# A change to a kernel

A Trainium2 kernel in Tile for eight cores. Each change is traced through the code before it is run; then its result is given, and at the end why.

## The inputs

From the reference program:

~~~python
D_MODEL = 1024
BATCH = 1
SEQ = 256
DEPTH = 1
GRID_W = 64
CTX_LEN = 256
HEAD_DIM = 64
RWKV_WIDTH = D_MODEL
RWKV_HEADS = RWKV_WIDTH // HEAD_DIM
DECAY_LORA = 64
ICLR_LORA = 64
GATE_LORA = 128
GN_EPS = 64e-5
NORM_EPS = 1e-12
CONV_WIDTH = D_MODEL
CONV_GROUPS = CONV_WIDTH // HEAD_DIM
CONV_K = 3
N_EXPERTS = 32
TOP_K = 4
D_FF = D_MODEL
SWIGLU_LIMIT = 7.0
SWIGLU_ALPHA = 1.702
MOE_BLOCK = 256
RMS_EPS = 1e-6
K_OFF = 0
V_OFF = K_OFF + RWKV_WIDTH
DECAY_OFF = V_OFF + RWKV_WIDTH
ICLR_OFF = DECAY_OFF + 2 * DECAY_LORA
STATE_COLS = ICLR_OFF + 2 * ICLR_LORA
R_OFF = STATE_COLS
GLORA_OFF = R_OFF + RWKV_WIDTH
SHIFT_COLS = GLORA_OFF + GATE_LORA
CONV_OFF = SHIFT_COLS
GATE_OFF = CONV_OFF + 3 * CONV_WIDTH
N_IN = GATE_OFF + 2 * D_MODEL
kernel_name = 'hybrid_rwkv7_shortconv_moe_diffusion_block'
~~~

The reference program's inputs, by name, type and shape, before any split over the cores:

~~~text
x: bfloat16 [1, 256, 1024]
c: bfloat16 [1, 1024]
ctx: bfloat16 [1, 256, 1024]
c_ctx: bfloat16 [1024]
w_ada: bfloat16 [1, 1024, 6144]
b_ada: bfloat16 [1, 6144]
norm_pre_mix: bfloat16 [1, 1024]
norm_post_mix: bfloat16 [1, 1024]
norm_pre_ffn: bfloat16 [1, 1024]
norm_post_ffn: bfloat16 [1, 1024]
w_in: bfloat16 [1, 1024, 8576]
mu_shift: bfloat16 [1, 3456]
w0: bfloat16 [1, 2, 1024]
w_decay_up: bfloat16 [1, 2, 64, 1024]
a0: bfloat16 [1, 2, 1024]
w_iclr_up: bfloat16 [1, 2, 64, 1024]
k_k: bfloat16 [1, 1024]
k_a: bfloat16 [1, 1024]
r_k: bfloat16 [1, 16, 64]
w_gate_up: bfloat16 [1, 128, 1024]
ln_x_w: bfloat16 [1, 1024]
ln_x_b: bfloat16 [1, 1024]
conv_w: bfloat16 [1, 3, 1024]
w_out: bfloat16 [1, 1024, 1024]
w_router: bfloat16 [1, 1024, 32]
b_router: bfloat16 [1, 32]
w_exp_in: bfloat16 [1, 32, 1024, 2048]
b_exp_in: bfloat16 [1, 32, 2048]
w_exp_out: bfloat16 [1, 32, 1024, 1024]
b_exp_out: bfloat16 [1, 32, 1024]
~~~

## The kernel

This version passes the check below. Parts that the changes do not touch are left out, as marked.

~~~python
import contextlib
import math
import numpy as np
import concourse.bass as bass
import concourse.tile as tile
from concourse import mybir
BF = mybir.dt.bfloat16
F16 = mybir.dt.float16
F32 = mybir.dt.float32
OP = mybir.AluOpType
AF = mybir.ActivationFunctionType
GROUPS = [list(range(8))]
CEXP = 0.5 * math.exp(-0.5)
LN16 = math.log(16.0)
LN32 = math.log(32.0)
NSLOT = 128
NPRE = 10
NPRE2 = 8
def input_shard_spec():
    a = ("core_a", "core_b", "hbm")
    return {
        "w_ada": (None, None, a), "b_ada": (None, a),
        "w_decay_up": (None, None, None, a), "w_iclr_up": (None, None, None, a),
        "w0": (None, None, a), "a0": (None, None, a),
        "k_k": (None, a), "k_a": (None, a), "r_k": (None, a, None),
        "w_gate_up": (None, None, a), "ln_x_w": (None, a), "ln_x_b": (None, a),
        "conv_w": (None, None, a), "w_out": (None, a, None),
        "w_exp_in": (None, a, None, None), "b_exp_in": (None, a, None),
        "w_exp_out": (None, a, None, None), "b_exp_out": (None, a, None),
    }
# ... lines 31 to 47 left out
def _sel_table():
    t = np.zeros((128, 8), np.float32)
    p = np.arange(128)
    for j in range(4):
        t[:, j] = p % 4 == j
    t[:, 4] = p % 2 == 0
    t[:, 5] = p % 2 == 1
    t[:, 6] = p < 64
    t[:, 7] = p >= 64
    return t
def kernel(tc, ins, outs):
    nc = tc.nc
    V, S, G, T, SY = nc.vector, nc.scalar, nc.gpsimd, nc.tensor, nc.sync
# ... lines 61 to 65 left out
    def cost(eng, o, fast=False):
        if not hasattr(o, "shape"):
            o = o.ap
        n = 1
        for v in o.shape[1:]:
            n *= v
        load[eng] += 0.04 + n * 0.00086 if eng == "S" else 0.06 + n * (0.0006 if fast else 0.00105)
    def tt(eng, o, a, b, op):
        if eng is V:
            cost("V", o, True)
        return eng.tensor_tensor(out=o, in0=a, in1=b, op=op)
    def ts(eng, o, a, s1, op0, s2=None, op1=None):
        if eng is V:
            cost("V", o, True)
        if op1 is None:
            return eng.tensor_scalar(out=o, in0=a, scalar1=s1, scalar2=None, op0=op0)
        return eng.tensor_scalar(out=o, in0=a, scalar1=s1, scalar2=s2, op0=op0, op1=op1)
    def stt(o, a, s, b, op0, op1):
        cost("V", o)
        return V.scalar_tensor_tensor(out=o, in0=a, scalar=s, in1=b, op0=op0, op1=op1)
    def act(o, i, f, **k):
        cost("S", o)
        return S.activation(o, i, f, **k)
    def mm(o, l, r, start=True, stop=True, **k):
        return T.matmul(o, l, r, start=start, stop=stop, **k)
    def evac(o, i, scale=None, eng=None):
        n = 1
        for v in o.shape[1:]:
            n *= v
        if eng == "S" or eng is None and load["S"] + n * 0.00086 <= load["V"] + n * 0.00105:
            cost("S", o)
            return S.activation(o, i, AF.Copy) if scale is None else act(o, i, AF.Copy, scale=scale)
        cost("V", o)
        return V.tensor_copy(o, i) if scale is None else V.tensor_scalar(out=o, in0=i, scalar1=scale, scalar2=None, op0=OP.mult)
    def after(a, b):
        tc.add_manual_dep(a.ins, b.ins.name, mybir.DependencyInfo(mybir.DependencyClass.NoSync, mybir.DependencyReason.DATA), reason="issue order")
    def rebalance():
        load["V"] = load["S"] = 0.0
    w1 = ins["w_exp_in"][0]
    w2 = ins["w_exp_out"][0]
    with tc.tile_pool(name="glob", bufs=1) as gp, tc.tile_pool(name="wexp", bufs=NPRE) as wp, contextlib.ExitStack() as octx:
        cst = gp.tile([128, 20, 128], F16, name="cst")
        ident = cst[:, C_ID, :]
        x2T = gp.tile([128, 8, 32], F32, name="x2T")
        g2n = gp.tile([128, 8], F32, name="g2n")
        h2all = gp.tile([128, 2, 1024], F16, name="h2all")
        gall = gp.tile([128, 2, 4], F32, name="gall")
        wchunks = {}
        def wsrc(e, part):
            if part < 4:
                fo = 1024 * (part % 2) + 512 * (part // 2)
                return w1[e, :, fo:fo + 512] if isinstance(e, int) else w1[e, :, fo:fo + 512].rearrange("o k f -> (o k) f")
            fo = 512 * (part - 4)
            return w2[e, :, fo:fo + 512] if isinstance(e, int) else w2[e, :, fo:fo + 512].rearrange("o k f -> (o k) f")
        def load_chunk(e, part, wp_=None):
            t = (wp_ or wp).tile([128, 8, 512], BF, name="wc", tag="wc")
            SY.dma_start(t[:], wsrc(e, part).rearrange("(k p) f -> p k f", p=128))
            wchunks[e, part] = t
        with contextlib.ExitStack() as mctx:
            mp = mctx.enter_context(tc.tile_pool(name="mix", bufs=1))
            pp = mctx.enter_context(tc.tile_pool(name="psm", bufs=8, space=bass.MemoryType.PSUM))
            mgc = tc.tile_pool(name="mixg", bufs=1, side="right")
            mgp = mgc.__enter__()
            mwc = tc.tile_pool(name="mixw", bufs=1)
            mw_ = mwc.__enter__()
            mac = tc.tile_pool(name="mixa", bufs=1)
            ma = mac.__enter__()
            def bank(dt=F32):
                return pp.tile([128, 512 if dt == F32 else 1024], dt, name="bk", tag="bk")
            prm = mp.tile([128, 128], BF, name="prm")
            rows = {}
            nrow = [0]
            def prow(key, ap, n, eng):
                rows[key] = nrow[0]
                eng.dma_start(prm[nrow[0]:nrow[0] + n, :], ap)
                nrow[0] += n
# ... lines 142 to 145 left out
            wada = ma.tile([128, 8, 768], BF, name="wada", tag="big")
            xt = ma.tile([128, 4, 1024], BF, name="xt")
            xo = mp.tile([32, 1024], BF, name="xo")
            sel = mp.tile([128, 8], F32, name="sel")
            def load_ada(q):
                SY.dma_start(wada[:, 4 * q:4 * q + 4, :],
                             ins["w_ada"][0, 512 * q:512 * q + 512, :].rearrange("(k p) f -> p k f", p=128))
# ... lines 153 to 158 left out
            CC = nrow[0]
# ... lines 160 to 173 left out
            CA = nrow[0]
            wz = {}
            wv = ins["w_in"][0].rearrange("(k p) f -> p k f", p=128)
            wdu = ma.tile([128, 128], BF, name="wdu")
            wiu = ma.tile([128, 128], BF, name="wiu")
            wgu = ma.tile([128, 128], BF, name="wgu")
            def load_z(nm):
                _, off, sh = [b for b in blocks if b[0] == nm][0]
                w = 256 if nm == "lwa" else 128
                t = wz[nm] if nm in wz else (mgp if nm in ("gc", "xin", "ga", "gbr", "gb") else ma).tile([128, 8, w], BF, name="wz_" + nm)
                SY.dma_start(t[:], wv[:, :, bass.ds(off + pid * 128, 128)] if sh else wv[:, :, off:off + w])
                wz[nm] = t
            load_z("k")
            idb = mp.tile([128, 128], BF, name="idb")
            V.tensor_copy(idb[:], ident)
            pc = mp.tile([128, 128], F32, name="pc")
            def col(key, k=0, n=1):
                return pc[:, rows[key] + k:rows[key] + k + n]
            def pcols(a, b):
                pt = bank(BF)
                T.transpose(pt[:, :b], prm[:b, :], idb[:b, :b])
                V.tensor_copy(pc[:, a:b], pt[:, a:b])
            pcols(0, CC)
            sil = ma.tile([128, 8, 2], F16, name="sil")
            tnh = ma.tile([128, 16], F32, name="tnh")
# ... lines 199 to 205 left out
            modm = ma.tile([128, 6, 2], F32, name="modm")
            ts(V, modm[:], psm[:, :12].rearrange("p (i s) -> p i s", s=2), 0.5, OP.mult)
            tt(V, modm[:], modm[:], col("bada", 0, 6).unsqueeze(2).to_broadcast([128, 6, 2]), OP.add)
            moda = gp.tile([128, 8, 12], F32, name="moda")
# ... lines 210 to 213 left out
            gate_t = ma.tile([128, 8, 256], BF, name="wz_lwa")
# ... lines 215 to 232 left out
            NR = nrow[0]
            for c in range(2):
                SY.dma_start(xo[16 * c:16 * c + 16, :], ins["x"][0, bass.ds(pid * 16 + 128 * c, 16), :])
            wo = mp.tile([128, 1024], BF, name="wo")
            SY.dma_start(wo[:], ins["w_out"][0])
            wr = mp.tile([128, 8, 32], BF, name="wr")
            G.dma_start(wr[:], ins["w_router"][0].rearrange("(k p) e -> p k e", p=128))
            br = mp.tile([1, 32], BF, name="br")
# ... lines 241 to 244 left out
            gs = mp.tile([128, 8, 2], F32, name="gs")
            for s_ in range(2):
                gs_inst = stt(gs[:, :, s_], mall[:, 8:16, s_], 1.0, col("npm", 0, 8), OP.add, OP.mult)
            nhalf = mp.tile([128, 8], F32, name="nhalf")
            V.memset(nhalf[:], -0.5)
            ss = mp.tile([128, 4], F32, name="ss")
            junk = ma.tile([128, 1024], F16, name="junk")
            rst = mp.tile([128, 4], F32, name="rst")
            dg = ma.tile([128, 4, 128], F16, name="dg")
            bx = ma.tile([128, 2, 6], F32, name="bx")
            ba = ma.tile([128, 2], F32, name="ba")
# ... lines 256 to 270 left out
            hTx = mgp.tile([128, 8, 256], F16, name="hTx")
            hTc = ma.tile([128, 8, 256], F16, name="hTc")
# ... lines 273 to 278 left out
            def zblock(nm, n, w0=0):
                ps = bank()
                sk = dict(skip_group_check=True)
                for k in range(8):
                    if n == 512:
                        mm(ps[:, :256], wz[nm][:, k, w0:w0 + 128], hTc[:, k, :], k == 0, False, **sk)
                    mm(ps[:, n - 256:n], wz[nm][:, k, w0:w0 + 128], hTx[:, k, :], k == 0 and n == 256, k == 7, **sk)
                return ps
            Dm = {}
            def shift_mats(nm, eng):
                n = 256 if nm in ("r", "lg") else 512
                D = ma.tile([128, 7, 128], F16, name="D_" + nm)
                msc = ma.tile([128, 7], F32, name="msc_" + nm)
# ... lines 292 to 303 left out
            def zraw(nm, n, w0=0, key=None):
                ps = zblock(nm, n, w0)
                z16 = ma.tile([128, 512], F16, name="z16", tag="z16", bufs=3)
                evac(z16[:, :n], ps[:, :n])
                return z16, n, key or nm
            def shift(zz):
                z16, n, nm = zz
                D = Dm[nm]
# ... lines 312 to 325 left out
            hw0 = mp.tile([128, 4], F32, name="hw0")
            ts(V, hw0[:, 0:2], col("w0", 0, 2), 0.5, OP.mult)
            ts(V, hw0[:, 2:4], col("a0", 0, 2), 0.5, OP.mult)
            cka = mp.tile([128, 1], F32, name="cka")
            ts(V, cka[:], col("k_a"), -1.0, OP.mult, 2.0, OP.add)
            bls = mp.tile([128, 2], F32, name="bls")
            V.memset(bls[:, 0:1], -LN16)
            V.memset(bls[:, 1:2], -LN32)
            b16 = mp.tile([128, 1], F32, name="b16")
            V.memset(b16[:], LN16)
            smask = ma.tile([128, 512], F32, name="smask")
# ... lines 337 to 339 left out
            for d in range(2):
                dl = ma.tile([128, 16], F32, name=f"dl{d}")
# ... lines 342 to 344 left out
            k16 = mw_.tile([128, 512], F16, name="k16")
            v16 = mw_.tile([128, 512], F16, name="v16")
            r16 = mw_.tile([128, 256], F16, name="r16")
            la16 = ma.tile([128, 512], F16, name="la16")
            tl16 = ma.tile([128, 512], F16, name="tl16")
            sg16 = ma.tile([128, 256], F16, name="sg16")
            sel2 = sel[:, 6:8]
            scr = ma.tile([128, 6, 512], F32, name="scr", tag="big")
            ep = mp.tile([128, 2, 16], F32, name="ep")
            At, Bt, Kt, Rt, kd2, ex, tas = [], [], [], [], [], [], []
            dcs = {}
            def decay_a(d):
# ... lines 357 to 361 left out
                C = scr[:, 2 + d, :]
# ... lines 363 to 365 left out
                mc = ma.tile([128, 16], F32, name=f"mc{d}")
                lc = ma.tile([128, 16], F32, name=f"lc{d}")
# ... lines 368 to 381 left out
            def decay_b(d):
                C, Dx = dcs[d]
                eA = ma.tile([128, 512], F16, name=f"eA{d}")
                eB = ma.tile([128, 512], F16, name=f"eB{d}")
                eR = ma.tile([128, 256], F16, name=f"eR{d}")
# ... lines 387 to 396 left out
            def iclr(d):
                pa = bank()
                mm(pa[:], wiu[64 * d:64 * d + 64, :], la16[64 * d:64 * d + 64, :])
                ta = ma.tile([128, 512], F16, name=f"ta{d}")
                act(ta[:], pa[:], AF.Tanh, scale=0.5, bias=hw0[:, 2 + d:3 + d])
                kd = mw_.tile([128, 512], F16, name=f"kd{d}")
                act(kd[:], ta[:], AF.Identity, scale=col("k_a"), bias=cka[:])
                tt(V, kd[:], kd[:], k16[:], OP.mult)
                tas.append(ta)
                kd2.append(kd)
# ... lines 407 to 414 left out
            ksq = ma.tile([128, 512], F32, name="ksq")
            act(ksq[:], psk[:], AF.Square, scale=col("k_k"))
            evac(k16[:], psk[:], eng="S")
            kq = ma.tile([128, 512], F16, name="kq")
# ... lines 419 to 424 left out
            kn = mw_.tile([128, 8], F32, name="kn")
# ... lines 426 to 435 left out
            kne = ma.tile([128, 8, 64], F16, name="kne")
# ... lines 437 to 440 left out
            kk16 = mw_.tile([128, 512], F16, name="kk16")
# ... lines 442 to 444 left out
            for d in range(2):
                eA, eB, eR = ex[d]
                at = mw_.tile([128, 512], F16, name=f"at{d}")
                bt = mw_.tile([128, 512], F16, name=f"bt{d}")
                kt = mw_.tile([128, 512], F16, name=f"kt{d}")
                rt = mw_.tile([128, 256], F16, name=f"rt{d}")
# ... lines 451 to 461 left out
            g1n = mp.tile([128, 8], F32, name="g1n")
            tt(V, g1n[:], mall[:, 16:24, 0], col("npo", 0, 8), OP.mult)
            gs2 = mp.tile([128, 8], F32, name="gs2")
# ... lines 465 to 470 left out
            gg = mw_.tile([128, 256], F16, name="gg")
            evac(gg[:], psg[:, :256], eng="S")
            for nm in ("gc", "xin", "gb", "ga", "gbr"):
                raw[nm] = mw_.tile([128, 256], F16, name="raw_" + nm)
            def gate_block(nm):
                psl = zblock(nm, 256)
                if nm in ("ga", "gbr"):
                    act(raw[nm][:], psl[:, :256], AF.Tanh, scale=0.5)
                else:
                    evac(raw[nm][:], psl[:, :256], eng="S")
            epsc = gp.tile([128, 2], F32, name="epsc")
            G.memset(epsc[:, 0:1], 1e-6)
            G.memset(epsc[:, 1:2], 64e-5 / 256)
            dum = gp.tile([128, 2], F32, name="dum")
# ... lines 485 to 491 left out
            cv = mw_.tile([128, 256], F16, name="cv")
            bvl = raw["ga"]
            rb = raw["xin"]
            rkc = mp.tile([128, 1], F32, name="rkc")
            def branch_a():
                u16 = raw["gc"]
                tt(V, u16[:], u16[:], raw["xin"][:], OP.mult)
                ts(V, cv[:], u16[:], col("conv", 1), OP.mult)
                stt(cv[:, 1:], u16[:, :255], col("conv", 0), cv[:, 1:], OP.mult, OP.add)
            def branch_b():
                u16 = raw["gc"]
                stt(cv[:, :255], u16[:, 1:], col("conv", 2), cv[:, :255], OP.mult, OP.add)
                tt(V, cv[:], raw["gb"][:], cv[:], OP.mult)
                stt(cv[:], raw["gbr"][:], 1.0, cv[:], OP.add, OP.mult)
            def branch_c():
                stt(gg[:], raw["ga"][:], 1.0, gg[:], OP.add, OP.mult)
                ts(V, rkc[:], col("r_k"), 0.25, OP.mult)
                tt(V, rb[:], kd2[0][:, 256:], kd2[1][:, 256:], OP.add)
                stt(rb[:], rb[:], rkc[:], r16[:], OP.mult, OP.mult)
            def branch_d():
                psb = bank()
                mm(psb[:, :256], cst[:, C_BLK, :], rb[:])
                tt(V, bvl[:], psb[:, :256], v16[:, 256:], OP.mult)
                stt(bvl[:], bvl[:], col("ln_x_b"), gg[:], OP.add, OP.mult)
                tt(V, cv[:], cv[:], bvl[:], OP.add)
                ts(V, gg[:], gg[:], col("ln_x_w"), OP.mult)
            mac.__exit__(None, None, None)
            mkc = tc.tile_pool(name="mixk", bufs=1, reuse_waits="tile")
            mk_ = mkc.__enter__()
            mbc = tc.tile_pool(name="mixb", bufs=1, reuse_waits="tile")
            mb_ = mbc.__enter__()
            RHS = mk_.tile([128, 2, 2, 4, 128], F16, name="RHS")
            Btok = mk_.tile([128, 2, 4, 128], F16, name="Btok")
            Ktok = mk_.tile([128, 2, 4, 128], F16, name="Ktok")
            Vtok = mk_.tile([128, 4, 128], F16, name="Vtok")
            def tok_v():
                pv = bank(F16)
                for i in range(4):
                    T.transpose(pv[:, 128 * i:128 * i + 128], v16[:, 128 * i:128 * i + 128], ident)
                evac(Vtok[:].rearrange("p i c -> p (i c)"), pv[:, :512], eng="S")
            def tok(d, which):
                src = (At, Bt, Kt)[which][d]
                pv = bank(F16)
                for i in range(4):
                    T.transpose(pv[:, 128 * i:128 * i + 128], src[:, 128 * i:128 * i + 128], ident)
                if which == 0:
                    evac(RHS[:, :, d, :, 0:64], pv[:, :512].rearrange("p (i h c) -> p h i c", i=4, h=2), eng="S")
                else:
                    evac((None, Btok, Ktok)[which][:, d, :, :].rearrange("p i c -> p (i c)"), pv[:, :512], eng="S")
            rebalance()
            nWZ = mk_.tile([128, 2, 2, 4, 128], F16, name="nWZ")
            PT = mk_.tile([128, 2, 2, 2, 128], F16, name="PT")
            QT = mk_.tile([128, 2, 2, 2, 128], F16, name="QT")
            GT = mk_.tile([128, 2, 2, 128], F16, name="GT")
            M16 = mk_.tile([128, 2, 16, 64], F16, name="M16")
            N16 = mk_.tile([128, 2, 16, 64], F16, name="N16")
            S0 = mk_.tile([128, 2, 16, 64], F16, name="S0")
            I4 = ident.unsqueeze(1).to_broadcast([128, 4, 128])
            sk = dict(skip_group_check=True)
            def cm(c0, flip=False):
                m_ = cst[:, c0 + 1:c0 - 1:-1, :] if flip else cst[:, c0:c0 + 2, :]
                return m_.unsqueeze(2).to_broadcast([128, 2, 2, 128])
            def masked(o, ps, c0, flip=False, eng=V):
                return tt(eng, o, ps, cm(c0, flip), OP.mult)
            def v4(ps):
                return ps[:].rearrange("p (d i c) -> p d i c", d=2, i=2)
            def qn(ap4):
                return ap4.rearrange("p d i c -> p (d i c)")
            def q4(t, q):
                return t[:, q // 2, q % 2, :]
            units = {}
            def tl4(nm, ph, h, bufs=1):
                return mb_.tile([128, 2, 2, 128], F16, name=f"{nm}{h}{ph}", tag=f"{nm}{h}{ph}", bufs=bufs)
            def unit_a(ph, h):
# ... lines 566 to 581 left out
                X = tl4("X", ph, h, 2)
                tt(G, X[:].rearrange("p d i c -> p (d i) c"), X1[:].rearrange("p d i c -> p (d i) c"), I4, OP.add)
                units.setdefault(ph, {})[h] = [Lm, X1, X, None, ofs]
            def unit_of(ph, h, lv):
                masked(units[ph][h][4][lv][:], units[ph][h][0][:], C_OFF + 2 + 2 * lv, eng=G)
            def unit_t(ph, h):
                u = units[ph][h]
                psT = bank(F16)
                for q in range(4):
                    T.transpose(psT[:, 128 * q:128 * q + 128], q4(u[1], q), ident)
                Y = tl4("Y", ph, h, 2)
                tt(V, Y[:].rearrange("p d i c -> p (d i) c"), psT[:, :512].rearrange("p (q c) -> p q c", q=4), I4, OP.add)
                u[3] = Y
            def unit_b(ph, h):
                hs = slice(64 * h, 64 * h + 64)
                psB = bank()
                for q in range(4):
                    d, ii = q // 2, q % 2
                    sl = slice(128 * (2 * ph + ii), 128 * (2 * ph + ii) + 128)
                    mm(psB[:, 128 * q:128 * q + 128], Kt[d][hs, sl], At[d][hs, sl])
                Bm = tl4("Bm", ph, h)
                masked(Bm[:], v4(psB), C_STR, flip=True)
                return Bm
            def unit_v(ph, h, Bm):
                hs = slice(64 * h, 64 * h + 64)
                psV = bank()
                for q in range(4):
                    mm(psV[:, 64 * q:64 * q + 64], q4(Bm, q), Vtok[:, 2 * ph + q % 2, hs])
                evac(RHS[:, h, :, 2 * ph:2 * ph + 2, 64:128], psV[:, :256].rearrange("p (d i c) -> p d i c", d=2, i=2))
            def level_e(ph, lv):
                for h in range(2):
                    u = units[ph][h]
                    psE = bank()
                    for q in range(4):
                        mm(psE[:, 128 * q:128 * q + 128], q4(u[4][lv], q), q4(u[3], q))
                    E = tl4("E", ph, h, 1)
                    tt(V, E[:].rearrange("p d i c -> p (d i) c"), psE[:].rearrange("p (q c) -> p q c", q=4), I4, OP.add)
                    u.append(E)
            def level_xy(ph, lv):
                for h in range(2):
                    u = units[ph][h]
                    E = u.pop()
                    X = u[2]
# ... lines 625 to 637 left out
            def apply_t(ph):
                for h in range(2):
                    Y = units[ph][h][3]
                    psW = bank()
                    for q in range(4):
                        mm(psW[:, 128 * q:128 * q + 128], q4(Y, q), RHS[:, h, q // 2, 2 * ph + q % 2, :])
                    evac(nWZ[:, h, :, 2 * ph:2 * ph + 2, :], psW[:].rearrange("p (d i c) -> p d i c", d=2, i=2), -1.0)
            def pq(h):
                hs = slice(64 * h, 64 * h + 64)
                psP, psQ = bank(), bank()
                for q in range(4):
                    d, ii = q // 2, q % 2
                    sl = slice(256 + 128 * ii, 384 + 128 * ii)
                    rs = slice(128 * ii, 128 * ii + 128)
                    mm(psP[:, 128 * q:128 * q + 128], Bt[d][hs, sl], Rt[d][hs, rs])
                    mm(psQ[:, 128 * q:128 * q + 128], Kt[d][hs, sl], Rt[d][hs, rs])
                masked(PT[:, h], v4(psP), C_INC)
                masked(QT[:, h], v4(psQ), C_INC)
# ... lines 656 to 685 left out
            def gt():
                psG = bank()
                for d in range(2):
                    mm(psG[:, 256 * d:256 * d + 256], ident, Rt[d][:], d == 0, False, **sk)
                for h in range(2):
                    hs = slice(64 * h, 64 * h + 64)
                    for q in range(4):
                        d, ii = q // 2, q % 2
                        mm(psG[hs, 128 * q:128 * q + 128], nWZ[:, h, d, 2 + ii, 0:64], PT[:, h, d, ii, :], False, True, **sk)
                evac(GT[:].rearrange("p d i c -> p (d i c)"), psG[:])
# ... lines 696 to 747 left out
            wp2 = octx.enter_context(tc.tile_pool(name="wexp2", bufs=NPRE2, side="right", reuse_waits="tile"))
# ... lines 749 to 759 left out
            def y_intra(h, ii):
                hs = slice(64 * h, 64 * h + 64)
                for d in range(2):
                    mm(pyv[h][:, ii, :], QT[:, h, d, ii, :], Vtok[:, 2 + ii, hs], d == 0 and ii == 0, False, **sk)
                    mm(pyv[h][:, ii, :], PT[:, h, d, ii, :], nWZ[:, h, d, 2 + ii, 64:128], False, False, **sk)
            def y_state(step):
                for d in range(2):
                    c = orders[d][step] - 8
                    ii, j = c // 4, c % 4
                    for h in range(2):
                        hs = slice(64 * h, 64 * h + 64)
                        mm(pyv[h][32 * j:32 * j + 32, ii, :], GT[hs, d, ii, 32 * j:32 * j + 32], S0[hs, d, 8 + c, :],
                           False, step == 15 and d == 1, tile_position=(64 * h, 32 * j), **sk)
# ... lines 773 to 782 left out
            bst = mk_.tile([128, 2, 2, 6], F32, name="bst")
            bag = mk_.tile([128, 2, 2, 2], F32, name="bag")
            rsd = mk_.tile([128, 2, 2], F32, name="rsd")
            yn = mk_.tile([128, 2, 128], F16, name="yn")
# ... lines 787 to 799 left out
            mg = mp.tile([128, 256], F16, name="mg")
            tt(V, mg[:], pyt[:, :256], gg[:], OP.mult)
            tt(V, mg[:], mg[:], cv[:], OP.add)
            mkc.__exit__(None, None, None)
            mwc.__exit__(None, None, None)
            md_ = mctx.enter_context(tc.tile_pool(name="mixc", bufs=1, reuse_waits="tile"))
            mo_ = octx.enter_context(tc.tile_pool(name="moei", bufs=1, side="right", reuse_waits="tile"))
            binT = mo_.tile([128, 4, 128], BF, name="binT")
            G.memset(binT[:], 0.0)
            SY.dma_start(binT[:16], ins["b_exp_in"][0].rearrange("e (r p) -> r e p", p=128))
            boT = mo_.tile([128, 4, 128], BF, name="boT")
            G.memset(boT[:], 0.0)
            SY.dma_start(boT[:8], ins["b_exp_out"][0].rearrange("e (r p) -> r e p", p=128))
            idb16 = mo_.tile([128, 16], BF, name="idb16")
            G.tensor_copy(idb16[:], cst[:, C_ID, :16])
            gsu = [mo_.tile([128, 3, 512], F16, name=f"gsu{i}") for i in range(2)]
            yTs = mo_.tile([128, 8, NSLOT], F16, name="yTs")
            for t_ in gsu + [yTs]:
                G.memset(t_[:], 0.0)
            mxs = md_.tile([128, 8, 8, 32], F16, name="mxs")
            mxr = md_.tile([128, 8, 256], F16, name="mxr")
            for dp in range(4):
# ... lines 822 to 825 left out
                evac(mxs[:, :, 2 * dp:2 * dp + 2, :].rearrange("p s d (c q) -> p (d c) s q", c=2), po[:].rearrange("p (j s q) -> p j s q", j=4, s=8), 0.5, eng="SV"[dp % 2])
            with tc.collective(replica_groups=GROUPS, shared_outs=[mxr[:]], sems=1, stream="mix") as cc:
                cc.remote_dma_broadcast_einops(mxr[:], mxs[:].rearrange("p s d t -> p s (d t)"), remote_sem=cc.sems[0], rearrange="R p S f -> S p R f")
                cc.wait_inc(cc.sems[0], 16, acquire=[mxr[:]])
            xoT = md_.tile([128, 8, 32], F32, name="xoT")
# ... lines 831 to 834 left out
            def colrms(pool, pbank, src, nm):
                sq = pool.tile([128, 256], BF, name="sq" + nm)
                act(sq[:], src, AF.Square)
                p1 = pbank()
                for k in range(8):
                    mm(p1[:, :32], cst[:, C_ONE, :], sq[:, 32 * k:32 * k + 32], k == 0, k == 7)
                rc = pool.tile([128, 32], F32, name="rc" + nm)
                act(rc[:], p1[:, :32], AF.Abs_reciprocal_sqrt, scale=1.0 / 1024, bias=epsc[:, 0:1])
                return rc, rc[:].unsqueeze(1).to_broadcast([128, 8, 32])
            def kb(ap):
                return ap.unsqueeze(2).to_broadcast([128, 8, 32])
            pmx = bank()
            for r in range(8):
                mm(pmx[:, :256], ident, mxr[:, r, :], r == 0, r == 7)
            pmv = pmx[:, :256].rearrange("p (k t) -> p k t", k=8)
            _, rb1 = colrms(md_, bank, pmx[:, :256], "a")
            tt(V, x2T[:], pmv, kb(g1n[:]), OP.mult)
            tt(V, x2T[:], x2T[:], rb1, OP.mult)
            tt(V, x2T[:], x2T[:], xoT[:], OP.add)
            rc2, rb2 = colrms(md_, bank, x2T[:].rearrange("p k t -> p (k t)"), "b")
            h2T = md_.tile([128, 8, 32], F32, name="h2T")
            tt(V, h2T[:], x2T[:], kb(gs2[:]), OP.mult)
            tt(V, h2T[:], h2T[:], rb2, OP.mult)
            tt(V, h2T[:], h2T[:], kb(sh2), OP.add)
            h2h = md_.tile([128, 8, 32], F16, name="h2h")
            h2l = md_.tile([128, 8, 32], F16, name="h2l")
            V.tensor_copy(h2h[:], h2T[:])
            tt(V, h2l[:], h2T[:], h2h[:], OP.subtract)
            pl = bank()
            mm(pl[:32, :32], cst[0:1, C_ONE, :32], br[:], True, False)
            for k in range(8):
                mm(pl[:32, :32], h2h[:, k, :], wr[:, k, :], False, False)
            for k in range(8):
                mm(pl[:32, :32], h2l[:, k, :], wr[:, k, :], False, k == 7)
            ptk = bank(F16)
            for k in range(8):
                T.transpose(ptk[:32, 128 * k:128 * k + 128], h2h[:, k, :], ident)
            h2o = md_.tile([32, 1024], F16, name="h2o")
            act(h2o[:], ptk[:32, :], AF.Copy)
            act(dum[0:32, 1:2], h2o[:, 0:1], AF.Exp, scale=0.0)
            pwm = bank()
            for _ in range(14):
                mm(pwm[:], ident, cst[:, 0:4, :].rearrange("p a b -> p (a b)"))
            lg = md_.tile([32, 32], F32, name="lg")
            mx8 = md_.tile([32, 8], F32, name="mx8")
            gte = md_.tile([32, 32], F32, name="gte")
            msk = md_.tile([32, 32], F32, name="msk")
            gsm = md_.tile([32, 1], F32, name="gsm")
            V.tensor_copy(lg[:], pl[:32, :32])
            V.max(mx8[:], lg[:])
            ts(V, gte[:], lg[:], mx8[:, 0:1], OP.subtract)
            ts(V, msk[:], lg[:], mx8[:, 3:4], OP.is_ge)
            act(gte[:], gte[:], AF.Exp)
            act(dum[0:32, 0:1], gte[:, 0:1], AF.Sigmoid, scale=0.0)
            tt(V, gte[:], gte[:], msk[:], OP.mult)
            V.reduce_sum(gsm[:], gte[:], axis=mybir.AxisListType.X)
            V.reciprocal(gsm[:], gsm[:])
            ts(V, gte[:], gte[:], gsm[:], OP.mult)
            with tc.collective(replica_groups=GROUPS, shared_outs=[gall[:], h2all[:]], sems=2, stream="rt") as cc:
                for c in range(2):
                    cc.remote_dma_broadcast_einops(h2all[:, c, :], h2o[16 * c:16 * c + 16, :], remote_sem=cc.sems[1], repeat="R p f -> S (R p) f")
                for c in range(2):
                    cc.remote_dma_broadcast_einops(gall[:, c, :], gte[16 * c:16 * c + 16, :], remote_sem=cc.sems[0], rearrange="R p (S e) -> S (R p) e")
                cc.wait_inc(cc.sems[0], 32, acquire=[gall[:]])
                cc.wait_inc(cc.sems[1], 32, acquire=[h2all[:]])
        with tc.tile_pool(name="moe", bufs=1, reuse_waits="tile") as ep_, tc.tile_pool(name="pse", bufs=1, space=bass.MemoryType.PSUM) as pq:
            rebalance()
            def bank2(dt=F32):
                return pq.tile([128, 512 if dt == F32 else 1024], dt, name="bq", tag="bq", bufs=2)
            pxt = [pq.tile([128, 512], F32, name=f"pxt{i}") for i in range(2)]
            pgt = [pq.tile([128, 512], F32, name=f"pgt{i}") for i in range(4)]
            for e, p_ in order[NPRE + NPRE2:]:
                load_chunk(e, p_)
            msk4 = ep_.tile([128, 2, 4], F16, name="msk4")
            ts(V, msk4[:], gall[:], 0.0, OP.is_gt)
            pp_ = bank2()
            for c in range(2):
                mm(pp_[:, 8:12], cst[:, C_ONE, :], msk4[:, c, :], c == 0, c == 1)
            mm(pp_[:, 0:4], cst[:, C_TRI, :], msk4[:, 0, :])
            mm(pp_[:, 4:8], cst[:, C_TRI, :], msk4[:, 1, :], True, False)
            mm(pp_[:, 4:8], cst[:, C_ONE, :], msk4[:, 0, :], False, True)
            cnt = ep_.tile([1, 5], mybir.dt.int32, name="cnt")
            ts(V, cnt[:, 0:4], pp_[0:1, 8:12], float(NSLOT), OP.min, 1.0, OP.max)
            V.tensor_reduce(cnt[:, 4:5], pp_[0:1, 8:12], axis=mybir.AxisListType.X, op=OP.max)
            for _ in range(4):
                mm(pgt[0][:], ident, cst[:, 0:4, :].rearrange("p a b -> p (a b)"))
            ET = mybir.EngineType
            engs = [ET.PE, ET.DVE, ET.Activation, ET.SP, ET.Pool]
            loads, nreg = nc.values_load_multi_w_load_instructions(cnt[0:1, 0:5], engines=engs, min_val=0, max_val=256, skip_runtime_bounds_check_because="clamped to 1..128; the fifth is a count of 256 tokens")
            cmax = nreg[4]
            def shapes(e):
                one, slots, four = cregs[T]
                return T.move_shape([T.shape_register(3 * e + i) for i in range(3)],
                                    [[(one, nreg[e]), (one, one), (one, one), (one, one)],
                                     [(one, nreg[e]), (slots, four), (one, one), (one, one)],
                                     [(0, nreg[e]), (one, four), (one, one), (one, one)]])
            def shapes2(e):
                for q_ in (V, S):
                    one, slots, four = cregs[q_]
                    q_.move_shape([q_.shape_register(e)], [[(one, nreg[e]), (slots, four), (one, one), (one, one)]])
            shapes(0)
            def dv(q_, e, ap):
                return ap.rearrange("p (f s) -> p f s", f=4).shape_from_register(q_.shape_register(e))
            pos = ep_.tile([128, 2, 4], F32, name="pos")
            stt(pos[:].rearrange("p c e -> p (c e)"), pp_[:, :8], 1.0, msk4[:].rearrange("p c e -> p (c e)"), OP.add, OP.mult)
            ts(V, pos[:], pos[:], -1.0, OP.add)
            Sel = ep_.tile([128, 2, 4, NSLOT], BF, name="Sel")
            SelT = ep_.tile([128, 4, 256], F16, name="SelT")
            iota = cst[:, C_IOTA, :]
            def select(e, p_):
                for c in range(2):
                    i_ = ts(V, Sel[:, c, e, :], iota, p_(c), OP.is_equal)
                return i_
            def select_t(e):
                sg = ep_.tile([128, 2, NSLOT], F16, name="SelG", tag="SelG", bufs=2)
                pt_ = bank2(F16)
                for c in range(2):
                    ts(V, sg[:, c, :], iota, pos[:, c, e:e + 1], OP.is_equal, gall[:, c, e:e + 1], OP.mult)
                    T.transpose(pt_[:, 128 * c:128 * c + 128], sg[:, c, :], ident)
                evac(SelT[:, e, :], pt_[:, :256], eng="S")
            ye = ep_.tile([128, 4, 1024], F16, name="ye")
            xes = {}
            def gather(e):
                xe = ep_.tile([128, 8, NSLOT], BF, name="xe", tag="xe", bufs=2)
                sr = T.shape_register(3 * e)
                for hf in range(2):
                    for kk in range(4):
                        k = 4 * hf + kk
                        for c in range(2):
                            mm(pxt[hf][:, 128 * kk:128 * kk + 128].shape_from_register(sr), h2all[:, c, 128 * k:128 * k + 128], Sel[:, c, e, :].shape_from_register(sr), c == 0, c == 1, **sk)
                    q_, ov = (V, S)[hf], xe[:, 4 * hf:4 * hf + 4, :].rearrange("p k s -> p (k s)")
                    if hf == 0:
                        V.tensor_copy(dv(V, e, ov), dv(V, e, pxt[hf][:]))
                    else:
                        S.activation(dv(S, e, ov), dv(S, e, pxt[hf][:]), AF.Copy)
                xes[e] = xe
            acs = {}
            def gate_up(e, hf):
                xe = xes[e]
                if hf == 0:
                    acs[e] = ep_.tile([128, 8, NSLOT], BF, name="ac", tag="ac", bufs=2)
                s1, s2, s3 = (T.shape_register(3 * e + i) for i in range(3))
                g_, s_, u_ = (gsu[hf][:, i, :] for i in range(3))
                for w in range(2):
                    pg = pgt[2 * hf + w]
                    qt = 2 * w + hf
                    mm(pg[:].rearrange("p (f s) -> p f s", f=4).shape_from_register(s2), binT[:, e, :], idb16[:, 4 * qt:4 * qt + 4].unsqueeze(2).to_broadcast([128, 4, 128]).shape_from_register(s3), True, False, **sk)
                    for ff in range(4):
                        for k in range(8):
                            mm(pg[:, 128 * ff:128 * ff + 128].shape_from_register(s1), wchunks[e, 2 * hf + w][:, k, 128 * ff:128 * ff + 128], xe[:, k, :].shape_from_register(s1), False, k == 7, **sk)
                    if w == 0:
                        ts(V, dv(V, e, g_), dv(V, e, pg[:]), 7.0, OP.min)
                        S.activation(dv(S, e, s_), dv(S, e, g_), AF.Sigmoid, scale=1.702)
                    else:
# ... lines 989 to 1007 left out
            def down_t(e):
                for n in range(2):
                    pt_ = bank2(F16)
                    for dd in range(4):
                        T.transpose(pt_[:, 128 * dd:128 * dd + 128], yTs[:, 4 * n + dd, :], ident)
                    evac(ye[:, e, 512 * n:512 * n + 512], pt_[:, :512], eng="VS"[n])
            wp2_row = ep_.tile([1, 2048], BF, name="brow", tag="y4")
            borow = ep_.tile([1, 1024], BF, name="borow", tag="z2")
            after(loads[1], select(0, lambda c: pos[:, c, 0:1]))
            shapes2(0)
            gather(0)
# ... lines 1019 to 1021 left out
            for e in range(1, 4):
                select(e, lambda c: pos[:, c, e:e + 1])
            def rest():
                wb = [p_.tile([128, 8, 512], BF, name="wc", tag="wc") for p_ in (wp, wp, wp, wp, wp2, wp2)]
                sc, sd = (wp2.tile([128, 4096], F16, name="wc", tag="wc") for _ in range(2))
                brow = wp2_row[:]
                with tc.For_i(0, 4, 1) as ei:
                    es = bass.ds(ei, 1)
                    for p_ in range(6):
                        SY.dma_start(wb[p_][:], wsrc(es, p_).rearrange("(k p) f -> p k f", p=128))
                    SY.dma_start(brow, ins["b_exp_in"][0, es, :])
                    SY.dma_start(borow[:], ins["b_exp_out"][0, es, :])
                    pg2 = ep_.tile([128, 2, 2], F32, name="pg2")
                    ts(V, pg2[:, 0, :].unsqueeze(2), pos[:, :, es], -float(NSLOT), OP.add)
                    V.tensor_copy(pg2[:, 1, :].unsqueeze(2), gall[:, :, es])
                    s2 = sc[:, 0:256].rearrange("p (c s) -> p c s", c=2)
                    sg2 = sc[:, 256:512].rearrange("p (c s) -> p c s", c=2)
                    sT2, xe, ac = sc[:, 512:768], sc[:, 1024:2048].rearrange("p (k s) -> p k s", k=8), sd[:, 0:1024]
                    acT, y2 = sd[:, 1024:2048], sd[:, 2048:3072]
                    pt_ = bank2(F16)
                    for c in range(2):
                        ts(V, s2[:, c, :], iota, pg2[:, 0, c:c + 1], OP.is_equal)
                        ts(V, sg2[:, c, :], s2[:, c, :], pg2[:, 1, c:c + 1], OP.mult)
                        T.transpose(pt_[:, 128 * c:128 * c + 128], sg2[:, c, :], ident)
                    V.tensor_copy(sT2, pt_[:, :256])
                    for hf in range(2):
                        for kk in range(4):
                            for c in range(2):
                                mm(pxt[hf][:, 128 * kk:128 * kk + 128], h2all[:, c, 512 * hf + 128 * kk:512 * hf + 128 * kk + 128], s2[:, c, :], c == 0, c == 1)
                        V.tensor_copy(xe[:, 4 * hf:4 * hf + 4, :].rearrange("p k s -> p (k s)"), pxt[hf][:])
                    for hf in range(2):
                        for w in range(2):
                            fo = 1024 * w + 512 * hf
                            mm(pgt[2 * hf + w][:], cst[0:1, C_ONE, :], brow[:, fo:fo + 512], True, False)
                            for k in range(8):
                                mm(pgt[2 * hf + w][:], xe[:, k, :], wb[2 * hf + w][:, k, :], False, k == 7)
                        g_, u_ = sc[:, 2048:2560], sc[:, 2560:3072]
                        t_ = sc[:, 3072:3584]
                        ts(V, g_, pgt[2 * hf][:], 7.0, OP.min)
                        act(t_, g_, AF.Tanh, scale=0.851)
                        ts(V, u_, pgt[2 * hf + 1][:], 7.0, OP.min, -7.0, OP.max)
                        stt(u_, u_, 1.0, g_, OP.add, OP.mult)
                        stt(ac[:, 512 * hf:512 * hf + 512], t_, 1.0, u_, OP.add, OP.mult)
                    pt_ = bank2(F16)
                    for f in range(8):
                        T.transpose(pt_[:, 128 * f:128 * f + 128], ac[:, 128 * f:128 * f + 128], ident)
                    V.tensor_copy(acT, pt_[:])
                    for n in range(2):
                        py_ = bank2()
                        mm(py_[:], cst[0:1, C_ONE, :], borow[:, 512 * n:512 * n + 512], True, False)
                        for f in range(8):
                            mm(py_[:], acT[:, 128 * f:128 * f + 128], wb[4 + n][:, f, :], False, f == 7)
                        ts(V, y2[:, 512 * n:512 * n + 512], py_[:], 0.5, OP.mult)
                    for dp in range(4):
                        pf = bank2()
                        for dd in range(2):
                            dt = 2 * dp + dd
                            mm(pf[:, 256 * dd:256 * dd + 256], y2[:, 128 * dt:128 * dt + 128], sT2)
                        fv = fxs[:, :, 2 * dp:2 * dp + 2, :].rearrange("p s d (c q) -> p (d c) s q", c=2)
                        tt(V, fv, pf[:].rearrange("p (j s q) -> p j s q", j=4, s=8), fv, OP.add)
# ... lines 1082 to 1095 left out
            fxs = ep_.tile([128, 8, 8, 32], F16, name="fxs", tag="x4")
# ... lines 1097 to 1103 left out
            down_t(3)
            act(dum[0:32, 0:1], dum[0:32, 1:2], AF.Abs_reciprocal_sqrt)
            for dp in range(4):
                pf = pcm[dp]
# ... lines 1108 to 1111 left out
            with tc.If(cmax > NSLOT, preferred_fallthrough_block=False):
                rest()
            fxr = ep_.tile([128, 8, 256], F16, name="fxr", tag="y4")
            with tc.collective(replica_groups=GROUPS, shared_outs=[fxr[:]], sems=1, stream="ffn") as cc:
                cc.remote_dma_broadcast_einops(fxr[:], fxs[:].rearrange("p s d t -> p s (d t)"), remote_sem=cc.sems[0], rearrange="R p S f -> S p R f")
                cc.wait_inc(cc.sems[0], 16, acquire=[fxr[:]])
            pmx = bank2()
            for r in range(8):
                mm(pmx[:, :256], ident, fxr[:, r, :], r == 0, r == 7)
            _, rb3 = colrms(ep_, bank2, pmx[:, :256], "c")
            fo_ = ep_.tile([128, 8, 32], F32, name="fo_")
            tt(V, fo_[:], pmx[:, :256].rearrange("p (k t) -> p k t", k=8), kb(g2n[:]), OP.mult)
            tt(V, fo_[:], fo_[:], rb3, OP.mult)
            ob = ep_.tile([128, 8, 32], BF, name="ob")
            tt(V, ob[:], fo_[:], x2T[:], OP.add)
            idb2 = ep_.tile([128, 128], BF, name="idb2")
            V.tensor_copy(idb2[:], ident)
            oo = ep_.tile([32, 1024], BF, name="oo", tag="z2")
            for hf in range(2):
                pt_ = bank2(BF)
                for k in range(4):
                    T.transpose(pt_[:32, 128 * k:128 * k + 128], ob[:, 4 * hf + k, :], idb2[:])
                evac(oo[:, 512 * hf:512 * hf + 512], pt_[:32, :512], eng="SV"[hf])
            oall = ep_.tile([128, 2, 1024], BF, name="oall", tag="x4")
            with tc.collective(replica_groups=GROUPS, shared_outs=[oall[:]], sems=1, stream="out") as cc:
                for c in range(2):
                    cc.remote_dma_broadcast_einops(oall[:, c, :], oo[16 * c:16 * c + 16, :], remote_sem=cc.sems[0], repeat="R p f -> S (R p) f")
# ... lines 1139 to 1141 left out
~~~

## The check

Each version is built for the chip and then run in the instruction-level simulator with its race detector on. The run must end, and the outputs must be finite and agree with the reference within bounds. A version can fail by a data race, a semaphore race, a deadlock, NaN or inf, wrong values, a read of memory that it has not written, or a refusal by the build. The simulator fills memory that was never written with NaN and refuses most reads of bytes that still belong to an earlier tile. Tile gives a tile its slot at its first write; tiles of one tag take their slots in the order in which the code first writes them, while other ready work may be reordered; a deadlock over slots is found when the kernel is built.

## Change 1, to the kernel above

~~~diff
--- before.py
+++ after.py
@@ -843,6 +843,14 @@
                 return rc, rc[:].unsqueeze(1).to_broadcast([128, 8, 32])
             def kb(ap):
                 return ap.unsqueeze(2).to_broadcast([128, 8, 32])
+            wide = cst[:, 0:4, :].rearrange("p a b -> p (a b)")
+            wr32 = md_.tile([128, 8, 32], F32, name="wr32")
+            V.tensor_copy(wr32[:], wr[:])
+            def warm(n, t_=None):
+                t_ = bank() if t_ is None else t_
+                for _ in range(n):
+                    mm(t_[:], ident, wide)
+            warm(10)
             pmx = bank()
             for r in range(8):
                 mm(pmx[:, :256], ident, mxr[:, r, :], r == 0, r == 7)
@@ -857,39 +865,29 @@
             tt(V, h2T[:], h2T[:], rb2, OP.mult)
             tt(V, h2T[:], h2T[:], kb(sh2), OP.add)
             h2h = md_.tile([128, 8, 32], F16, name="h2h")
-            h2l = md_.tile([128, 8, 32], F16, name="h2l")
-            V.tensor_copy(h2h[:], h2T[:])
-            tt(V, h2l[:], h2T[:], h2h[:], OP.subtract)
+            act(h2h[:], h2T[:], AF.Copy)
+            act(dum[0:32, 1:2], rc2[0:32, 0:1], AF.Exp, scale=0.0)
             pl = bank()
             mm(pl[:32, :32], cst[0:1, C_ONE, :32], br[:], True, False)
             for k in range(8):
-                mm(pl[:32, :32], h2h[:, k, :], wr[:, k, :], False, False)
-            for k in range(8):
-                mm(pl[:32, :32], h2l[:, k, :], wr[:, k, :], False, k == 7)
+                mm(pl[:32, :32], h2T[:, k, :], wr32[:, k, :], False, k == 7)
             ptk = bank(F16)
             for k in range(8):
                 T.transpose(ptk[:32, 128 * k:128 * k + 128], h2h[:, k, :], ident)
-            h2o = md_.tile([32, 1024], F16, name="h2o")
-            act(h2o[:], ptk[:32, :], AF.Copy)
-            act(dum[0:32, 1:2], h2o[:, 0:1], AF.Exp, scale=0.0)
-            pwm = bank()
-            for _ in range(14):
-                mm(pwm[:], ident, cst[:, 0:4, :].rearrange("p a b -> p (a b)"))
-            lg = md_.tile([32, 32], F32, name="lg")
+            warm(16)
             mx8 = md_.tile([32, 8], F32, name="mx8")
             gte = md_.tile([32, 32], F32, name="gte")
-            msk = md_.tile([32, 32], F32, name="msk")
             gsm = md_.tile([32, 1], F32, name="gsm")
-            V.tensor_copy(lg[:], pl[:32, :32])
-            V.max(mx8[:], lg[:])
-            ts(V, gte[:], lg[:], mx8[:, 0:1], OP.subtract)
-            ts(V, msk[:], lg[:], mx8[:, 3:4], OP.is_ge)
+            h2o = md_.tile([32, 1024], F16, name="h2o")
+            V.max(mx8[:], pl[:32, :32])
+            ts(V, gte[:], pl[:32, :32], mx8[:, 0:1], OP.subtract)
+            act(h2o[:, 0:512], ptk[:32, 0:512], AF.Copy)
             act(gte[:], gte[:], AF.Exp)
-            act(dum[0:32, 0:1], gte[:, 0:1], AF.Sigmoid, scale=0.0)
-            tt(V, gte[:], gte[:], msk[:], OP.mult)
+            act(dum[0:32, 0:1], gsm[:], AF.Sigmoid, scale=0.0)
+            V.tensor_copy(h2o[:, 512:], ptk[:32, 512:])
+            stt(gte[:], pl[:32, :32], mx8[:, 3:4], gte[:], OP.is_ge, OP.mult)
             V.reduce_sum(gsm[:], gte[:], axis=mybir.AxisListType.X)
-            V.reciprocal(gsm[:], gsm[:])
-            ts(V, gte[:], gte[:], gsm[:], OP.mult)
+            ts(V, gte[:], gte[:], gsm[:], OP.divide)
             with tc.collective(replica_groups=GROUPS, shared_outs=[gall[:], h2all[:]], sems=2, stream="rt") as cc:
                 for c in range(2):
                     cc.remote_dma_broadcast_einops(h2all[:, c, :], h2o[16 * c:16 * c + 16, :], remote_sem=cc.sems[1], repeat="R p f -> S (R p) f")
@@ -914,7 +912,7 @@
             mm(pp_[:, 4:8], cst[:, C_TRI, :], msk4[:, 1, :], True, False)
             mm(pp_[:, 4:8], cst[:, C_ONE, :], msk4[:, 0, :], False, True)
             cnt = ep_.tile([1, 5], mybir.dt.int32, name="cnt")
-            ts(V, cnt[:, 0:4], pp_[0:1, 8:12], float(NSLOT), OP.min, 1.0, OP.max)
+            ts(V, cnt[:, 0:4], pp_[0:1, 8:12], float(NSLOT), OP.max, 128.0, OP.min)
             V.tensor_reduce(cnt[:, 4:5], pp_[0:1, 8:12], axis=mybir.AxisListType.X, op=OP.max)
             for _ in range(4):
                 mm(pgt[0][:], ident, cst[:, 0:4, :].rearrange("p a b -> p (a b)"))
@@ -937,6 +935,7 @@
                 return ap.rearrange("p (f s) -> p f s", f=4).shape_from_register(q_.shape_register(e))
             pos = ep_.tile([128, 2, 4], F32, name="pos")
             stt(pos[:].rearrange("p c e -> p (c e)"), pp_[:, :8], 1.0, msk4[:].rearrange("p c e -> p (c e)"), OP.add, OP.mult)
+            stt(pos[:].rearrange('p c e -> p (c e)'), msk4[:].rearrange('p c e -> p (c e)'), 108.0, pos[:].rearrange('p c e -> p (c e)'), OP.mult, OP.add)
             ts(V, pos[:], pos[:], -1.0, OP.add)
             Sel = ep_.tile([128, 2, 4, NSLOT], BF, name="Sel")
             SelT = ep_.tile([128, 4, 256], F16, name="SelT")
@@ -1058,10 +1057,10 @@
                         g_, u_ = sc[:, 2048:2560], sc[:, 2560:3072]
                         t_ = sc[:, 3072:3584]
                         ts(V, g_, pgt[2 * hf][:], 7.0, OP.min)
-                        act(t_, g_, AF.Tanh, scale=0.851)
+                        act(t_, g_, AF.Sigmoid, scale=1.702)
                         ts(V, u_, pgt[2 * hf + 1][:], 7.0, OP.min, -7.0, OP.max)
                         stt(u_, u_, 1.0, g_, OP.add, OP.mult)
-                        stt(ac[:, 512 * hf:512 * hf + 512], t_, 1.0, u_, OP.add, OP.mult)
+                        tt(V, ac[:, 512 * hf:512 * hf + 512], t_, u_, OP.mult)
                     pt_ = bank2(F16)
                     for f in range(8):
                         T.transpose(pt_[:, 128 * f:128 * f + 128], ac[:, 128 * f:128 * f + 128], ident)
@@ -1071,7 +1070,7 @@
                         mm(py_[:], cst[0:1, C_ONE, :], borow[:, 512 * n:512 * n + 512], True, False)
                         for f in range(8):
                             mm(py_[:], acT[:, 128 * f:128 * f + 128], wb[4 + n][:, f, :], False, f == 7)
-                        ts(V, y2[:, 512 * n:512 * n + 512], py_[:], 0.5, OP.mult)
+                        V.tensor_copy(y2[:, 512 * n:512 * n + 512], py_[:])
                     for dp in range(4):
                         pf = bank2()
                         for dd in range(2):
@@ -1109,7 +1108,7 @@
                     dt = 2 * dp + dd
                     mm(pf[:, 256 * dd:256 * dd + 256], ye[:, 3, 128 * dt:128 * dt + 128], SelT[:, 3, :], False, True, **sk)
                 evac(fxs[:, :, 2 * dp:2 * dp + 2, :].rearrange("p s d (c q) -> p (d c) s q", c=2), pf[:].rearrange("p (j s q) -> p j s q", j=4, s=8), eng="SV"[dp % 2])
-            with tc.If(cmax > NSLOT, preferred_fallthrough_block=False):
+            with tc.If(cmax > 20, preferred_fallthrough_block=False):
                 rest()
             fxr = ep_.tile([128, 8, 256], F16, name="fxr", tag="y4")
             with tc.collective(replica_groups=GROUPS, shared_outs=[fxr[:]], sems=1, stream="ffn") as cc:
~~~

### Trace

1. Hunks in diff order.
- Before `pmx`: a view `wide` of `cst`, a new tile `wr32` (F32, 1 KiB per partition, pool `mixc`), a helper `warm`, and a call `warm(10)` on a `bk` PSUM slot.
- Router: `h2l`, `lg`, `msk` and `pwm` go. `h2h` moves to ScalarE, the Exp preload reads `rc2`, and the logits come from `h2T` and `wr32`. `warm(16)` is added, softmax reads `pl` in PSUM, `h2o` is filled in halves, and the Sigmoid preload reads `gsm`.
- `cnt`: the bounds become max 128, then min 128.
- `pos`: a new `stt` adds 108 times the mask.
- `rest()`: Tanh becomes Sigmoid and the 0.5 at `y2` goes.
- `tc.If`: the threshold goes from `NSLOT` to 20.

2. `warm(10)`: `t_ = bank()` takes one `bk` slot, and ten matmuls `mm(t_[:], ident, wide)` write 512 F32 columns, exactly one bank. `cst[:, 0:4, :]` gives 4*128 = 512 moving columns. Each has start and stop true, so nothing is accumulated and nothing reads the bank. The tag has 8 slots, and the slot frees after the last matmul because there is no other accessor. The `pwm` tile of the old code had the same shape. Closed.

3. `wr32`: who writes it? `V.tensor_copy(wr32[:], wr[:])` reads `wr`, filled by `G.dma_start(wr[:], ...)`, and writes all 8*32 F32 values. The reader `mm(pl[:32, :32], h2T[:, k, :], wr32[:, k, :], ...)` follows in program order. Both operands are F32, with K = 128, M = 32 and N = 32. The group starts with the bias matmul (start true), then k = 0..7 accumulate, with stop at k = 7. `h2T` is F32 and fully written by the `tt` on `sh2`. Closed.

4. `act(h2h[:], h2T[:], AF.Copy)` writes all of `h2h` before the transposes into `ptk`. The preload `act(dum[0:32, 1:2], rc2[0:32, 0:1], AF.Exp, scale=0.0)` reads `rc2`, which is [128, 32] F32 and written inside `colrms` by the Abs_reciprocal_sqrt activation. Its value is finite, so exp(0) = 1 lands in `dum`. Closed.

5. Are the PSUM operands legal? `V.max(mx8[:], pl[:32, :32])` has one PSUM input. `ts(V, gte[:], pl..., mx8[:, 0:1], OP.subtract)` has PSUM plus an SBUF scalar. `stt(gte[:], pl..., mx8[:, 3:4], gte[:], OP.is_ge, OP.mult)` has one PSUM tensor and one SBUF tensor. The Trainium skill's PSUM page allows VectorE at most one tensor input from PSUM, and each instruction keeps to it. `OP.divide` by `gsm` replaces a reciprocal and a multiply, which is arithmetically the same.

6. `h2o` halves: ScalarE reads `ptk[:32, 0:512]` and VectorE reads `ptk[:32, 512:]`. Both lie in one 2 KiB bank (1024 F16). Could they collide? The Trainium skill's PSUM page says two engines reading one bank and quadrant together do collide. Both accesses belong to one tile, and Tile serializes a same-bank pair of two engines within a tensor. The two halves cover 0..1023, so the broadcast of `h2o` finds all bytes written. Closed.

7. The Sigmoid preload: `act(dum[0:32, 0:1], gsm[:], AF.Sigmoid, scale=0.0)`. Who writes `gsm` before it? The tile is created by `gsm = md_.tile([32, 1], F32, name="gsm")`, and creation writes nothing. The lines between are `h2o = ...`, `V.max(mx8...)`, `ts(... gte ...)`, `act(h2o...)` and `act(gte...)`, and none names `gsm`. The first writer is `V.reduce_sum(gsm[:], gte[:], ...)`, three instructions after the preload. The removed line read `gte[:, 0:1]`, which was already written.
Can reordering save it? A write that comes later in program order is a write after a read, so it must follow the read. `scale=0.0` does not remove the read, since the instruction still streams the 32 elements. `gsm` has no slot at that point, for a slot comes with the first write. Whatever address it has, its 32 elements were never written under that name: they hold NaN fill or another tile's bytes. This stands on every schedule and every core.

8. `cnt`: max(count, 128) then min 128 gives 128 for every expert, so all shapes are full and lie inside 0..256. `cnt[:, 4:5]` still holds the true maximum.

9. `pos`: for a chosen token of rank r the value is (r + 1) + 108 - 1 = r + 108; for an unchosen token it is -1. Rank 0 takes slot 108, rank 19 takes slot 127, and rank 20 gives 128, outside `iota`. In `rest()`, `pg2` is `pos - 128`, so rank 20 maps to 0 and rank 147 to 127; unchosen tokens give -129. Both paths together serve ranks 0..147. With 256 tokens and 4 of 32 experts the mean count is 32. The `stt` has in0 `msk4`, in1 `pos` and an output in place over the same elements. Closed.

10. `tc.If(cmax > 20)`: `rest()` is now very likely to run. Is its arithmetic right? `t_` = sigmoid(1.702 g), `u_` = (u + 1) g, and `ac` is their product, the full activation. The old chain had twice this and halved `y2` after the bias, which would have halved the bias also; the new `tensor_copy` keeps the bias whole. The weight parts agree: part 2hf + w starts at 1024 w + 512 hf, which equals `fo`. `fxs` is written by the `evac` lines before its in-place add. `sc` and `sd` hold 4096 F16 = 8 KiB, as `wc` does. Nothing fails here in the printed lines.

11. Weighing. The `pos` shift, the count bounds and the If threshold form a consistent exercise of the overflow path and give right values. The certain fault is the preload of step 7: it reads `gsm` before any instruction writes it, and it is met in the router, well before the expert stage. A NaN in `dum[0:32, 0:1]` would be only a later symptom, because the read itself comes first. The forecast is a failure by a read of never-written memory.

Verdict before the run: it reads memory that it has not written, or goes out of bounds (chance of passing: 6 in 100).

### Result

The version read memory that it had not written, or went out of bounds.

~~~text
concourse.bass_interp.WorkerFailure: Worker process crashed during simulation: 1 (exit code 1), 2 (exit code 1), 3 (exit code 1), 4 (exit code 1), 5 (exit code 1), 6 (exit code 1), 7 (exit code 1), 8 (exit code 1)
Worker 1 raised RuntimeError: Attempt to read data for sbuf tensor gsm_1999 (id: 252) accessed memory that's potentially conflicting with
- gg_706 (line 471, id: 120)
(The other workers' errors are in this exception's `raised`, and on stderr.)
~~~

## Trying a fix

Step 7 already found this fault. The message names it: the read for gsm_1999 meets bytes that still conflict with gg_706, the earlier pool's tile gg, since no write has yet given gsm its place. The reader is the Sigmoid preload; it needs an input that is written and ready early.

~~~diff
--- before.py
+++ after.py
@@ -884,5 +884,5 @@
             act(h2o[:, 0:512], ptk[:32, 0:512], AF.Copy)
             act(gte[:], gte[:], AF.Exp)
-            act(dum[0:32, 0:1], gsm[:], AF.Sigmoid, scale=0.0)
+            act(dum[0:32, 0:1], gte[:, 0:1], AF.Sigmoid, scale=0.0)
             V.tensor_copy(h2o[:, 512:], ptk[:32, 512:])
             stt(gte[:], pl[:32, :32], mx8[:, 3:4], gte[:], OP.is_ge, OP.mult)
~~~

The preload now reads gte after the Exp activation has written it, so gsm is first touched by its own reduce_sum, and the table preload stays before the mask multiply. The remaining risk is in what the first fault hid: the overflow path, now taken at counts above 20, the in-place stt on gte, and the F32 router matmuls. Steps 3, 5, 9 and 10 hold on the printed lines, so a pass is likely. Chance of passing: 80 in 100.

The patched version stopped with an error in the simulator.

~~~text
concourse.bass_interp.WorkerFailure: Worker process crashed during simulation: 1 (exit code 1), 2 (exit code 1), 3 (exit code 1), 4 (exit code 1), 5 (exit code 1), 6 (exit code 1), 7 (exit code 1), 8 (exit code 1)
Worker 1 raised NotImplementedError: DVE TensorScalarPtr wait:S[DVE_88]>=207 out=[dt.float32@gte_1998_set:[[32, 32], [1, 32]]] in=[dt.float32@gte_1998_set:[[32, 32], [1, 32]], dt.float32@gsm_1999_set:[[1, 32], [1, 1]]] op0=AluOpType.divide reverse0=False op1=AluOpType.bypass reverse1=False apply_transpose=False is_tensor_scalar_addr=False is_scalar_tensor_tensor=False is_tensor_tensor_scan=False negate_second_output=False  update:S[DVE_88]++1 layer=timed_kernel: divide has no VectorE implementation on trn2 (neuron-cc rejects it); use GpSimd
(The other workers' errors are in this exception's `raised`, and on stderr.)
~~~

### A second try, on top of the first

The first fault is gone: the run passes the Sigmoid preload and stops later in the same softmax. The first patch was right, and a second fault that it hid now shows. The message names a VectorE tensor_scalar with output gte_1998, inputs gte_1998 and gsm_1999, and op0 divide, and says that divide has no VectorE implementation on trn2. That is the line `ts(V, gte[:], gte[:], gsm[:], OP.divide)`, which the change put in place of a reciprocal and a multiply. Step 5 judged only its arithmetic, not whether the engine has the operation. A repair has to normalise each row of 32 gates by its sum in gsm with operations that their engine has. The reciprocal in place on gsm and the multiply do this in SBUF and ran in the passing kernel. No other printed line uses OP.divide.

~~~diff
--- before.py
+++ after.py
@@ -888,5 +888,6 @@
             stt(gte[:], pl[:32, :32], mx8[:, 3:4], gte[:], OP.is_ge, OP.mult)
             V.reduce_sum(gsm[:], gte[:], axis=mybir.AxisListType.X)
-            ts(V, gte[:], gte[:], gsm[:], OP.divide)
+            V.reciprocal(gsm[:], gsm[:])
+            ts(V, gte[:], gte[:], gsm[:], OP.mult)
             with tc.collective(replica_groups=GROUPS, shared_outs=[gall[:], h2all[:]], sems=2, stream="rt") as cc:
                 for c in range(2):
~~~

Both instructions stand in the passing kernel with these shapes. The row sum is at least exp(0) = 1 from the largest logit, so the reciprocal is finite, and Tile orders it between reduce_sum and the multiply. No tile or space is added. What remains is code not yet reached: the shifted positions, full counts of 128 and the loop in rest(), which the threshold of 20 very likely enters. The printed arithmetic there holds for ranks up to 147, so a pass is likely. Chance of passing: 83 in 100.

The patched version passed the check.

The run confirms both patches together: the preload reads `gte` after Exp wrote it, and VectorE gets operations it has. This cures both faults; the patched version was not run on a chip. It gives up the single divide, and the masking `stt`, which overwrites `gte`, has to wait for the preload's read. The 108 shift, the bounds and the threshold of 20 passed only together, so no hunk is proven alone.

## Why change 1 failed

The deciding rule is in the check's text: a tile gets its slot at its first write, and most reads of bytes that still belong to an earlier tile are refused. The passing kernel was protected because its preload read a tile that Exp had just written. The second rule comes from the simulator: an operation has to exist on the engine that is given it, and equal arithmetic does not settle that. There the reciprocal and the multiply protected the kernel.

On a chip the preload's stray value would go only to `dum[0:32, 0:1]`. Every printed later read of `dum` is of column 1, so that fault harms no printed result. The divide is different: by the message the compiler rejects it, so no kernel would reach the chip.

The trace in hindsight. Step 7 decided the first failure. It left open whether the bytes were NaN fill or another tile's, and the run showed the latter. Step 5 weighed the divide by its arithmetic and its operands' memories and did not ask whether VectorE has it, so the second fault was missed there. Step 9 rests on the left-out tables behind `C_TRI` and `C_IOTA`, and step 10 on the same table's ones for the bias. Step 11 says without a limit that the overflow changes give right values. By step 9 a token of rank above 147 gets a slot on neither path, while the two paths of the passing kernel reach rank 255. The passing run accepts the changes on its own inputs and does not show that longer counts are safe.

To carry over. When an instruction is moved or given a new source, check that the bytes it reads were written under that tile's name earlier in the code. This holds also for a dummy activation whose result nobody uses: `scale=0.0` still reads its input. When an operation is replaced by another, check that the engine has the new one.
